# A change to a kernel

A Trainium2 kernel in Tile. Each change is traced through the code before it is run; then its result is given, and at the end why.

## The inputs

From the reference program:

~~~python
D_MODEL = 1024
BATCH = 1
SEQ = 1024
DEPTH = 1
MIX_WIDTH = D_MODEL
CONV_CH = MIX_WIDTH // 2
RWKV_CH = MIX_WIDTH - CONV_CH
RWKV_HEAD = 64
RWKV_HEADS = RWKV_CH // RWKV_HEAD
CONV_WIDTH = 31
LORA_W = 64
LORA_A = 64
LORA_G = 128
RWKV_PROJ = 3 * RWKV_CH + LORA_W + LORA_A + LORA_G
IN_PROJ = 2 * CONV_CH + RWKV_PROJ
RWKV_SPLITS = [RWKV_CH, 2 * RWKV_CH, 3 * RWKV_CH, 3 * RWKV_CH + LORA_W, 3 * RWKV_CH + LORA_W + LORA_A]
PEER_HEADS = 8
PEER_NKEYS = 128
PEER_EXPERTS = PEER_NKEYS * PEER_NKEYS
PEER_DQ = 256
PEER_TOPK = 16
PEER_CHUNK = 128
RMS_EPS = 1e-6
LN_EPS = 1e-5
GN_EPS = 64e-5
kernel_name = 'hymba_conv_rwkv7_peer_adaln_block'
F32 = jnp.float32
_drawn_inputs = setup_inputs
def setup_inputs(seed: int = 0) -> dict:
    key = jax.random.key(seed)
    ks = iter(jax.random.split(key, 32))
    def nrm(shape, scale):
        return scale * jax.random.normal(next(ks), shape, jnp.float32)
    def gain(shape):
        return 1.0 + nrm(shape, 0.02)
    L = DEPTH
    return {
        'x': nrm((BATCH, SEQ, D_MODEL), 1.0),
        'c': nrm((BATCH, D_MODEL), 1.0),
        'ada_w': nrm((L, D_MODEL, 6 * D_MODEL), D_MODEL ** -0.5),
        'ada_b': nrm((L, 6 * D_MODEL), 0.02),
        'norm_mix_g': gain((L, D_MODEL)),
        'w_in': nrm((L, D_MODEL, IN_PROJ), D_MODEL ** -0.5),
        'conv_dw_w': nrm((L, CONV_WIDTH, CONV_CH), CONV_WIDTH ** -0.5),
        'conv_dw_b': nrm((L, CONV_CH), 0.02),
        'conv_ln_w': gain((L, CONV_CH)),
        'conv_ln_b': nrm((L, CONV_CH), 0.02),
        'rwkv_mu': jax.random.uniform(next(ks), (L, RWKV_PROJ), jnp.float32),
        'rwkv_w0': jax.random.uniform(next(ks), (L, RWKV_CH), jnp.float32, -6.0, 1.0),
        'rwkv_w2': nrm((L, LORA_W, RWKV_CH), 0.5 * LORA_W ** -0.5),
        'rwkv_a0': nrm((L, RWKV_CH), 0.1),
        'rwkv_a2': nrm((L, LORA_A, RWKV_CH), 0.5 * LORA_A ** -0.5),
        'rwkv_g2': nrm((L, LORA_G, RWKV_CH), LORA_G ** -0.5),
        'rwkv_k_k': 0.85 + nrm((L, RWKV_CH), 0.02),
        'rwkv_k_a': gain((L, RWKV_CH)),
        'rwkv_r_k': nrm((L, RWKV_HEADS, RWKV_HEAD), 0.1),
        'rwkv_gn_w': gain((L, RWKV_CH)),
        'rwkv_gn_b': nrm((L, RWKV_CH), 0.02),
        'w_out': nrm((L, MIX_WIDTH, D_MODEL), MIX_WIDTH ** -0.5),
        'norm_ffn_g': gain((L, D_MODEL)),
        'peer_w_q': nrm((L, D_MODEL, PEER_HEADS * PEER_DQ), D_MODEL ** -0.5),
        'peer_sub_keys': nrm((L, PEER_HEADS, 2, PEER_NKEYS, PEER_DQ // 2), (PEER_DQ // 2) ** -0.5),
        'peer_u': nrm((L, PEER_EXPERTS, D_MODEL), D_MODEL ** -0.5),
        'peer_v': nrm((L, PEER_EXPERTS, D_MODEL), (PEER_HEADS * PEER_TOPK) ** -0.5),
        'final_g': gain((D_MODEL,)),
    }
def setup_inputs(seed=0):
    import zlib
    import numpy as np
    out = dict(_drawn_inputs(seed))
    spreads = {}
    factors = {'ada_b': 3.018,
     'norm_mix_g': 5.505,
     'conv_dw_b': 64.0,
     'conv_ln_w': 64.0,
     'conv_ln_b': 64.0,
     'rwkv_w2': 18.248,
     'rwkv_a0': 5.381,
     'rwkv_k_k': 24.2,
     'rwkv_k_a': 3.486,
     'rwkv_gn_w': 64.0,
     'rwkv_gn_b': 64.0,
     'norm_ffn_g': 64.0,
     'final_g': 9.455,
     'peer_w_q': 3.251,
     'peer_sub_keys': 3.223,
     'peer_u': 3.934,
     'peer_v': 3.241}
    for name, (base, spread) in spreads.items():
        noise = np.random.default_rng([zlib.crc32(name.encode()), seed]).standard_normal(out[name].shape)
        drawn = base * np.exp(spread * noise) if base else spread * noise
        out[name] = __import__('jax').numpy.asarray(drawn.astype(out[name].dtype))
    for name, factor in factors.items():
        out[name] = (out[name] * factor).astype(out[name].dtype)
    return out
~~~

## The kernel

This version passes the check below. Parts that the changes do not touch are left out, as marked.

~~~python
import math
from contextlib import ExitStack
import concourse.bass as bass
import concourse.tile as tile
from concourse import mybir
from concourse.masks import make_identity
from concourse._compat import with_exitstack
F32 = mybir.dt.float32
F32R = mybir.dt.float32r
I32 = mybir.dt.int32
U32 = mybir.dt.uint32
AF = mybir.ActivationFunctionType
ALU = mybir.AluOpType
AX = mybir.AxisListType
PSUM = bass.MemoryType.PSUM
DRAM = bass.MemoryType.DRAM
T = 1024
D = 1024
KB = D // 128
TAPS = 31
C = 64
NH = 8
TOPK = 16
def _groups():
    out, ends, n = [], [], 0
    for lo, hi in ((0, TOPK // 2), (TOPK // 2, TOPK)):
        for a in range(hi):
            b0, b1 = lo // (a + 1), hi // (a + 1)
            if b0 == b1:
                continue
            if out and len(ends) == (lo > 0) and out[-1][2:] == [b0, b1 - b0] and out[-1][0] + out[-1][1] == a:
                out[-1][1] += 1
            else:
                out.append([a, 1, b0, b1 - b0])
            n += b1 - b0
        ends.append(n)
    return out, ends
GROUPS, (NCAND8, NCAND) = _groups()
RMS_EPS = 1e-6
LN_EPS = 1e-5
GN_EPS = 64e-5
NEG = -3.0e38
ESCALE = -math.exp(-0.5)
COLS = {}
_o = 0
for _n, _w in (("c", 8), ("g_mix", 8), ("g_ffn", 8), ("g_fin", 8), ("mu", 14), ("dw_b", 4), ("ln_w", 4),
               ("ln_b", 4), ("k_k", 4), ("k_a", 4), ("r_k", 4), ("gn_w", 4), ("gn_b", 4), ("a0", 4),
               ("dw_w", 4 * TAPS), ("ada_b", 48)):
    COLS[_n] = (_o, _w)
    _o += _w
NCOL = _o
MACROS = [128, 128, 256, 256, 256]
GATHER = (0, 3, 6, 7)
GE = 4
RUN_EXPERTS = True
BIAS = {('use', 'DVE'): 0.0, ('useg', 'POOL'): 0.0, ('a', 'PE'): 0.0}
DoneDict = dict
ORDER = 'blcdaghy'
ROWS, PSA, CONV = 3, 2, 'vvgg'
HG = (2, 8)
AHEAD = {('fetch', None): 1000, ('use', None): 1000, ('useg', None): 1000, ('b', None): 2500, ('d', None): 2000,
         ('g', None): 2000, ('h', None): 2000, ('c', None): 1500, ('taps', None): 300}
FIRST = {'a': 3000, 'b': 2000, 'l': 1500, 'c': 500, 'd': 1000}
LEAD = 'xs'
HU = 2
SHARE = 4
GVP, GAP = 1.5, 1.5
class Op:
    __slots__ = ("eng", "fn", "a", "k", "outs", "ins", "dur", "lag", "dma")
    def __init__(self, eng, fn, a, k, outs, ins, dur, lag, dma=0.0):
        self.eng, self.fn, self.a, self.k, self.outs, self.ins = eng, fn, a, k, outs, ins
        self.dur, self.lag, self.dma = dur, lag, dma
class Wait:
    __slots__ = ("cond",)
    def __init__(self, cond):
        self.cond = cond
def _free(ap):
    n = 1
    for s in list(ap.shape)[1:]:
        n *= int(s)
    return n
def _isap(x):
    return isinstance(x, bass.AP)
class Eng:
    def __init__(self, name, eng):
        self._n, self._e = name, eng
    def __getattr__(self, m):
        fn = getattr(self._e, m)
        n = self._n
        def make(*a, **k):
            aps = [x for x in a if _isap(x)] + [x for x in k.values() if _isap(x)]
            out = k.get("out", a[0] if a else None)
            outs = [out.name]
            if n == "PE":
                mov = a[2] if len(a) > 2 else k["in_"]
                cols = _free(mov)
                st = a[1]
                cols = max(cols, _free(st))
                if m == "transpose" or (int(st.shape[0]) <= 64 and _free(st) <= 64):
                    dur = cols * 0.85
                elif mov.dtype == F32:
                    dur = cols * 1.68
                else:
                    dur = max(cols * 0.422, 107)
                lag = 330
            elif n == "ACT":
                dur = _free(out) / 1.2 + 93 + 92 * sum(_free(x) == 1 for x in aps if x is not out)
                if any(x.space == PSUM for x in aps):
                    dur -= 44
                lag = 100
# ... lines 111 to 139 left out
class Issue:
# ... lines 141 to 148 left out
        self.by = {}
# ... lines 150 to 154 left out
    def tile(self, pool, shape, dt, name, tag, bufs):
        t = pool.tile(shape, dt, name=name, tag=tag, bufs=bufs)
        ring = self.rings.setdefault((id(pool), tag), [])
        if len(ring) >= bufs:
            old = ring.pop(0)
            self.wr[t.name] = self.ac.get(old, 0.0)
            self.by[t.name] = None
        ring.append(t.name)
        return t
    def start(self, op):
        s = self.free.get(op.eng, 0.0)
        for n in op.ins:
            if self.by.get(n) != op.eng:
                s = max(s, self.wr.get(n, 0.0))
        return s
# ... lines 170 to 236 left out
def block_kernel(ctx, tc, xT, cols, ada_w, w_in, w0, w2a2, g2, w_out, w_q, keysT, peer_uv, peer_uT, outT, dbg=None):
# ... lines 238 to 240 left out
    V, A, PE, G = Eng("DVE", nc.vector), Eng("ACT", nc.scalar), Eng("PE", nc.tensor), Eng("POOL", nc.gpsimd)
    def LD(out, in_):
        nb = _free(out) * 4 * int(out.shape[0])
        return Op("SP", nc.sync.dma_start, (out, in_), {}, [out.name], [in_.name, out.name], 60, 0, dma=nb / 360.0)
    def ST(out, in_):
        nb = _free(out) * 4 * int(out.shape[0])
        return Op("ACT", nc.scalar.dma_start, (out, in_), {}, [out.name], [in_.name, out.name], 60, 0, dma=nb / 360.0)
    def GA(out, src, idx):
        return Op("POOL", nc.gpsimd.indirect_dma_start, (),
                  dict(out=out, out_offset=None, in_=src, in_offset=bass.IndirectOffsetOnAxis(ap=idx, axis=0)),
                  [out.name], [idx.name, out.name], 1050, 0, dma=2920.0)
    const = ctx.enter_context(tc.tile_pool(name="const", bufs=1))
    gat = ctx.enter_context(tc.tile_pool(name="gat", bufs=1))
    dram = ctx.enter_context(tc.tile_pool(name="dram", bufs=1, space=DRAM))
    psumC = ctx.enter_context(tc.tile_pool(name="psumC", bufs=1, space=PSUM))
    sel = ctx.enter_context(tc.tile_pool(name="sel", bufs=1))
    first = ExitStack()
    const1 = first.enter_context(tc.tile_pool(name="const1", bufs=1))
    act = first.enter_context(tc.tile_pool(name="act", bufs=1))
    rw = first.enter_context(tc.tile_pool(name="rw", bufs=1))
    gts = first.enter_context(tc.tile_pool(name="gts", bufs=1))
    psum = first.enter_context(tc.tile_pool(name="psum", bufs=1, space=PSUM))
    psumD = first.enter_context(tc.tile_pool(name="psumD", bufs=1, space=PSUM))
    second = {}
    def tl(pool, shape, name, tag=None, bufs=1, dt=F32):
        return iss.tile(pool, shape, dt, name, tag or name, bufs)
    def pA():
        return tl(psum, [128, 512], "pA", bufs=PSA)
    def pB(shape=(128, 4, 128)):
        return tl(psum, list(shape), "pB", bufs=3)
    def pC():
        return tl(psumC, [128, 512], "pC", bufs=1)
    def pL():
        return tl(psum, [128, 512], "pL", bufs=1)
    def pD():
        return tl(psumD, [128, 512], "pD", bufs=1)
    def pO(n):
        return pC() if n % 2 else tl(second["psum"], [128, 512], "po", bufs=1)
    def dump(name, ap):
        if dbg is not None and name in dbg:
            nc.sync.dma_start(dbg[name], ap)
    NT = sum(MACROS) // 128
    GT_ = [i for i in range(NT) if i in GATHER]
    DT_ = [i for i in range(NT) if i not in GATHER]
    ND = len(DT_)
    NTD = 128 * ND
    WB = 4
    SB = 2
    XB = 3
    CB = {}
    done = DoneDict(x1=0, xblk=0, taps=0, s=0, sused=0, xs=0, yin=0, ymt=0, conv=0, B=0, ym=0, sel=0, ada=0, fetch=0, used=0, lock=0, G=0)
    def soonest(*ways):
        return min(ways, key=lambda w: iss.free.get(w[-2]._n, 0.0) + w[-1])[0]
    def lock():
        return Wait(lambda: not done["lock"])
    vec, gps = nc.vector, nc.gpsimd
    col = const.tile([128, NCOL], F32, name="col")
    nc.sync.dma_start(col, cols)
    def cv(name, i=0, n=None):
        o, w = COLS[name]
        return col[:, o + i:o + i + (w - i if n is None else n)]
    ident = const.tile([128, 128], F32, name="ident")
    make_identity(nc, ident)
    onesD = const.tile([128, 128], F32, name="onesD")
    vec.memset(onesD, 1.0 / D)
    onesC = const1.tile([128, 128], F32, name="onesC")
    vec.memset(onesC, 1.0 / 512)
    oneh = const1.tile([128, 128], F32, name="oneh")
# ... lines 309 to 311 left out
    oneh64 = const1.tile([128, 128], F32, name="oneh64")
    vec.tensor_scalar(oneh64, oneh, 1.0 / 64, None, op0=ALU.mult)
    def select(out, src, pattern, base, cm, op, fill=0.0):
        gps.affine_select(out=out, in_=src, pattern=pattern, base=base, channel_multiplier=cm,
                          compare_op=op, fill=fill)
    MID = C // 2 - 1
    tri = const1.tile([128, 2, 128], F32, name="tri")
    scr = iss.tile(gat, [128, 128], F32, "scr", "row", ROWS)
    scr2 = iss.tile(gat, [128, 128], F32, "scr2", "row", ROWS)
# ... lines 321 to 331 left out
    gmask = const1.tile([128, 2, C], F32, name="gmask")
# ... lines 333 to 339 left out
    idc = const1.tile([128, C], F32, name="idc")
    vec.tensor_copy(idc[0:64], ident[0:64, 0:64])
    vec.tensor_copy(idc[64:128], ident[64:128, 64:128])
    NLEV = int(math.log2(C))
    lmask = const1.tile([128, NLEV, C], I32, name="lmask")
    work = iss.tile(gat, [128, 4, C], I32, "work", "row", ROWS)
# ... lines 346 to 356 left out
    lmaskT = const1.tile([128, NLEV, C], I32, name="lmaskT")
# ... lines 358 to 364 left out
    iota = const.tile([128, 128], F32, name="iota")
    gps.iota(iota, pattern=[[1, 128]], base=0, channel_multiplier=0, allow_small_or_imprecise_dtypes=True)
    w0b = const1.tile([128, 512], F32, name="w0b")
    w2a2_sb = const1.tile([128, 512], F32, name="w2a2_sb")
    g2_sb = const1.tile([128, 512], F32, name="g2_sb")
    epsc = {}
    for i, e in enumerate((RMS_EPS, LN_EPS, GN_EPS)):
        epsc[e] = const.tile([128, 1], F32, name="eps%d" % i)
        vec.memset(epsc[e], e)
    onemu = const1.tile([128, 14], F32, name="onemu")
    vec.tensor_scalar(onemu, cv("mu"), -1.0, 1.0, op0=ALU.mult, op1=ALU.add)
    oneka = const1.tile([128, 4], F32, name="oneka")
# ... lines 377 to 379 left out
    sc_col = const1.tile([128, 8], F32, name="sc_col")
# ... lines 381 to 383 left out
    ones1 = const1.tile([128, 1], F32, name="ones1")
    vec.memset(ones1, 1.0)
    sc_bc = iss.tile(gat, [128, 8, 128], F32, "sc_bc", "u2", 1)
    vec.tensor_copy(sc_bc, sc_col.unsqueeze(2).to_broadcast([128, 8, 128]))
    modc = const.tile([128, 48], F32, name="modc")
    a_mix = const1.tile([128, 8], F32, name="a_mix")
    a_ffn = const.tile([128, 8], F32, name="a_ffn")
    SH1, SC1, GT1, SH2, SC2, GT2 = (modc[:, 8 * i:8 * i + 8] for i in range(6))
    carry = const1.tile([128, 14], F32, name="carry")
    vec.memset(carry, 0.0)
    halo = const1.tile([128, 4, TAPS - 1], F32, name="halo")
    vec.memset(halo, 0.0)
    S = const1.tile([128, 4, 64], F32, name="S")
    vec.memset(S, 0.0)
    def weights(src, wtag):
        wt = []
        for hf in range(2):
            wt.append(tl(act if wtag == "A" else sel, [128, 4, 128], "wt" + wtag, bufs=WB))
            yield LD(wt[hf], src[:, 4 * hf:4 * hf + 4])
        return lambda k: wt[k // 4][:, k % 4, :]
# ... lines 404 to 431 left out
    def rsqrt(out, t, x, eps):
        yield A.activation(out, x, AF.Abs_reciprocal_sqrt, bias=epsc[eps] if eps else 0.0)
        yield V.scalar_tensor_tensor(t, x, eps, out, op0=ALU.add, op1=ALU.mult)
        yield V.scalar_tensor_tensor(t, t, -0.5, out, op0=ALU.mult, op1=ALU.mult)
        yield V.scalar_tensor_tensor(out, t, 1.5, out, op0=ALU.add, op1=ALU.mult)
    def mods(x, acol, shcol, n, pool, tag, ps):
        yield from norm(x, n, pool, tag, ps)
        yield from affine(x, acol, shcol)
    def norm(x, n, pool, tag, ps, wide=None):
        if wide is not None:
            yield A.activation(wide, x, AF.Square)
        for k in range(KB):
            if wide is None:
                sq = tl(pool, [128, n], "sq" + tag)
                yield A.activation(sq, x[:, k, :], AF.Square)
            yield PE.matmul(ps[:, :n], onesD, sq if wide is None else wide[:, k, :], start=k == 0, stop=k == KB - 1)
        rs = tl(sel, [128, n], "rsC", tag="qT") if tag == "C" else tl(pool, [128, n], "rs" + tag)
        sq = tl(pool, [128, n], "sq" + tag)
        yield from rsqrt(rs, sq, ps[:, :n], RMS_EPS)
        kn = 1024 // n
        for k in range(0, KB, kn):
            yield V.tensor_tensor(x[:, k:k + kn, :], x[:, k:k + kn, :],
                                  rs.unsqueeze(1).to_broadcast([128, kn, n]), op=ALU.mult)
    def affine(x, acol, shcol):
        for k in range(KB):
            if shcol is not None:
                yield A.activation(x[:, k, :], x[:, k, :], AF.Identity, scale=acol[:, k:k + 1],
                                   bias=shcol[:, k:k + 1])
            else:
                yield A.activation(x[:, k, :], x[:, k, :], AF.Copy, scale=acol[:, k:k + 1])
    xT_v = xT.rearrange("(k p) t -> p k t", p=128)
    outT_v = outT.rearrange("(k p) t -> p k t", p=128)
    XS, YM, YIN, SC, SEL = {}, {}, {}, {}, {}
# ... lines 465 to 479 left out
        nt, i0 = n // 128, t0 // 128
# ... lines 481 to 490 left out
        def proj(b):
            wt = yield from weights(w_in[b], "A")
            ps = pA()
            for k in range(KB):
                yield PE.matmul(ps[:, :n], wt(k), u[:, k, :], start=k == 0, stop=k == KB - 1)
            return ps[:, :n]
# ... lines 497 to 520 left out
    def stream_l():
        t0 = 0
        for n in MACROS:
            yield from macro_l(t0, n)
            t0 += n
    def macro_l(t0, n):
        nt, i0 = n // 128, t0 // 128
# ... lines 528 to 531 left out
        yield Wait(lambda: done["taps"] == 4 * (t0 // 128) + 4 * nt)
        rs = tl(act, [128, 256], "rsL")[:, :n]
        ps = pL()[:, :n]
        for c in range(4):
            yield PE.matmul(ps, onesC, cb[:, c, :], start=c == 0, stop=c == 3)
        yield A.copy(rs, ps)
        yield V.tensor_tensor(cb, cb, rs.unsqueeze(1).to_broadcast([128, 4, n]), op=ALU.subtract)
        ps = pL()[:, :n]
        for c in range(4):
# ... lines 541 to 543 left out
        sq = tl(act, [128, 256], "sqL")[:, :n]
        yield from rsqrt(rs, sq, ps, LN_EPS)
        yield V.tensor_tensor(cb, cb, rs.unsqueeze(1).to_broadcast([128, 4, n]), op=ALU.mult)
        yield Wait(lambda: done["ymt"] >= i0 + nt)
        for c in range(4):
# ... lines 549 to 556 left out
    def taps_pe(yin, o, c, n):
        ps = pL()[:, :n]
        for j in range(TAPS):
            if j % 2 == 0:
                dg = tl(act, [128, 2, 128], "dg", tag=("sqL", "rsL")[j // 2 % 2])
            yield A.activation(dg[:, j % 2, :], ident, AF.Copy, scale=cv("dw_w", c * TAPS + j, 1))
            if j % 2 or j == TAPS - 1:
                for q in range(j - j % 2, j + 1):
                    yield PE.matmul(ps, dg[:, q % 2, :], yin[:, c, q:q + n], start=q == 0, stop=q == TAPS - 1)
        yield A.activation(o, ps, AF.Identity, bias=cv("dw_b", c, 1))
    def taps_pool(yin, o, c, n):
        yield A.activation(o, yin[:, c, 0:n], AF.Identity, scale=cv("dw_w", c * TAPS, 1), bias=cv("dw_b", c, 1))
        for j in range(1, TAPS):
            t = tl(act, [128, 256], "tap", bufs=2)[:, :n]
            yield A.activation(t, yin[:, c, j:j + n], AF.Copy, scale=cv("dw_w", c * TAPS + j, 1))
            yield G.tensor_tensor(o, o, t, op=ALU.add)
    def taps_dve(yin, o, c, n):
        yield V.tensor_scalar(o, yin[:, c, 0:n], cv("dw_w", c * TAPS, 1), cv("dw_b", c, 1),
                              op0=ALU.mult, op1=ALU.add)
        for j in range(1, TAPS):
            yield V.scalar_tensor_tensor(o, yin[:, c, j:j + n], cv("dw_w", c * TAPS + j, 1), o,
                                         op0=ALU.mult, op1=ALU.add)
    def stream_taps(kind):
        t0 = 0
        for n in MACROS:
            yield Wait(lambda: t0 in CB)
            for c in range(4):
                if CONV[c] == kind:
                    yin, cb = CB[t0]
                    yield from dict(p=taps_pe, g=taps_pool, v=taps_dve)[kind](yin, cb[:, c, :], c, n)
                    done["taps"] += n // 128
            t0 += n
    def stream_y():
        for i in range(NT):
            yield Wait(lambda: done["ym"] >= i - 2)
            YM[i] = tl(act, [128, 8, 128], "ym", bufs=3)
            done["ymt"] = i + 1
    def stream_b():
        for i in range(NT):
            yield from rwkv_tile(i)
            done["B"] = i + 1
    def rt(name, tag=None, shape=(128, 4, 128)):
        return tl(rw, list(shape), name, tag=tag)
    def have(i, n):
        m = sum(1 for k in range(len(MACROS)) if sum(MACROS[:k + 1]) <= 128 * i)
        return lambda: done["xblk"] >= sum(MACROS[:m]) // 128 * 14 + MACROS[m] // 128 * n
    def rwkv_tile(i):
# ... lines 604 to 612 left out
        yield V.tensor_tensor(z, pz, w0b, op=ALU.add)
# ... lines 614 to 616 left out
        yield A.activation(z, z, AF.Tanh, scale=0.5)
        yield V.tensor_scalar(z, z, 0.5, 0.5, op0=ALU.mult, op1=ALU.add)
# ... lines 619 to 621 left out
        P = rt("P", "P")
# ... lines 623 to 646 left out
        yield PE.matmul(pn, oneh, t1, start=True, stop=True)
# ... lines 648 to 657 left out
        yield A.activation(gs, gl, AF.Tanh, scale=0.5)
        yield V.tensor_scalar(gs, gs, 0.5, 0.5, op0=ALU.mult, op1=ALU.add)
        AR = rt("AR", shape=(128, 4, 2, 128))
        BK = rt("BK", shape=(128, 4, 2, 2, C))
        yield V.scalar_tensor_tensor(AR[:, :, 0, :], kk, -1.0, Px, op0=ALU.mult, op1=ALU.mult)
        yield V.tensor_mul(AR[:, :, 1, :], r, P)
        yield V.scalar_tensor_tensor(kk, a, 1.0, kk, op0=ALU.add, op1=ALU.mult)
# ... lines 665 to 668 left out
        MT = rt("MT", "z", (128, NH, C))
        L = rt("L", shape=(128, NH, C))
        GR = rt("GR", shape=(128, 2, NH, C))
# ... lines 672 to 688 left out
        UV = [rt("UV%d" % c, ("Pn", "Px")[c], (128, NH, 64)) for c in range(2)]
# ... lines 690 to 725 left out
        def some():
            for op in extra:
                if op is None:
                    return
                yield op
# ... lines 731 to 733 left out
        TT = rt("TT", shape=(128, NH, C))
        yield A.copy(TT, idc.unsqueeze(1).to_broadcast([128, NH, C]))
        def both(k, p, pT):
            yield V.copy_predicated(Tc, lmask[:, k:k + 1, :].to_broadcast([128, NH, C]), p)
            yield V.copy_predicated(TT, lmaskT[:, k:k + 1, :].to_broadcast([128, NH, C]), pT)
# ... lines 739 to 771 left out
        WT = rt("WT", "k2")
# ... lines 773 to 808 left out
        yield PE.matmul(pm, oneh64, y, start=True, stop=True)
# ... lines 810 to 813 left out
        yield PE.matmul(pv, oneh64, sq, start=True, stop=True)
        rs = rt("yrs", "kk")
        yield from rsqrt(rs, sq, pv, GN_EPS)
        pg = pB()
        for p in range(4):
            yield PE.matmul(pg[:, p, :], g2_sb[:, p * 128:(p + 1) * 128], gs, start=True, stop=True)
        yield V.tensor_mul(y, y, rs)
        for p in range(4):
            yield V.scalar_tensor_tensor(y[:, p, :], y[:, p, :], cv("gn_w", p, 1), bon[:, p, :],
# ... lines 823 to 827 left out
    def stream_c():
        yield Wait(lambda: done["yin"])
        yield from ada_dve(range(4, 12), "C", pC, (sel, [128, 512], "adarow", "qT"))
        yield V.scalar_tensor_tensor(a_ffn, SC2, 1.0, cv("g_ffn"), op0=ALU.add, op1=ALU.mult)
        done["ada"] = 1
        t0 = 0
        for n in MACROS:
            yield from macro_c(t0, n)
            t0 += n
    def macro_c(t0, n):
        nt, i0 = n // 128, t0 // 128
        u2 = tl(sel, [128, 8, 256], "uC")[:, :, :n]
# ... lines 840 to 866 left out
        st = []
        for i in range(nt):
            dump("x1%d" % (t0 + 128 * i), u2[:, :, i * 128:(i + 1) * 128])
            s = dict(x1d=tl(dram, [128, 8, 128], "x1d", bufs=NT))
            if i0 + i in GT_:
                s["u2d"] = tl(dram, [128, 1024], "u2d", bufs=NT)
            yield LD(s["x1d"], u2[:, :, i * 128:(i + 1) * 128])
            st.append(s)
        wide = tl(gat, [128, 2, 8, 128], "sqw2", tag="row", bufs=ROWS)[:, 0] if not t0 and n == 128 else None
        yield from norm(u2, n, sel, "C", pC(), wide)
        yield from affine(u2, a_ffn, SH2)
# ... lines 878 to 884 left out
                        yield LD(u2T[:, :, m:m + 128], u2[:, :, i * 128:(i + 1) * 128])
                        continue
                    for q in range(2):
                        ps = pC()
                        for k in range(4):
                            yield PE.transpose(ps[:, k * 128:(k + 1) * 128], u2[:, q * 4 + k, i * 128:(i + 1) * 128], ident)
                        uh = tl(sel, [128, 512], "uh", tag="qT")
                        yield A.copy(uh, ps)
                        yield LD(st[i]["u2d"][:, q * 512:(q + 1) * 512], uh)
                    st[i]["put"] = 1
            kt = tl(sel, [128, 2, 128], "kt")
            yield LD(kt, keysT[h])
            qT = tl(sel, [128, 2, 256], "qT")
            for j in range(2):
                wt = yield from weights(w_q[2 * h + j], "C")
                ps = pC()[:, :n]
                for k in range(KB):
                    yield PE.matmul(ps, wt(k), u2[:, k, :], start=k == 0, stop=k == KB - 1)
                yield A.copy(qT[:, j, :n], ps)
            for i in range(nt):
                ps = pC()
                for j in range(2):
                    yield PE.matmul(ps[:, j * 128:(j + 1) * 128], qT[:, j, i * 128:(i + 1) * 128], kt[:, j, :],
                                    start=True, stop=True)
                yield Wait(lambda: done["sused"] >= done["s"] - 1)
                s = SC[done["s"]] = tl(sel, [128, 2, 128], "s", bufs=2)
                yield A.copy(s, ps[:, 0:256].rearrange("p (j n) -> p j n", j=2))
                done["s"] += 1
    def stream_d():
        t0 = 0
        for n in MACROS:
            nt, i0 = n // 128, t0 // 128
            t0 += n
            yield Wait(lambda: i0 + nt - 1 in SEL)
            st = [SEL[i0 + i] for i in range(nt)]
            for s in st:
                s.update(sv=tl(sel, [128, NH, 2, TOPK], "sv", bufs=2),
                         si=tl(sel, [128, NH, 2, TOPK], "si", bufs=2, dt=U32))
            hg = HG[min(i0, len(HG) - 1)]
            for h0 in range(0, NH, hg):
                for h in range(h0, h0 + hg):
                    for i in range(nt):
                        k = done["sused"]
                        yield Wait(lambda: done["s"] > k)
                        s = SC.pop(k)
                        for j in range(2):
                            yield from top16(s[:, j, :], st[i]["sv"][:, h, j, :], st[i]["si"][:, h, j, :], 128, 128)
                        done["sused"] += 1
                for i in range(nt):
                    yield from select_experts(st[i], i0 + i, h0, hg)
            for i in range(nt):
                yield from selected(st[i], i0 + i)
                done["sel"] = i0 + i + 1
    def top16(src, vals, idxs, n8, n):
        yield V.max(vals[:, 0:8], src[:, 0:n8])
        yield V.max_index(idxs[:, 0:8], vals[:, 0:8], src[:, 0:n8])
        yield V.match_replace(src[:, 0:n8], vals[:, 0:8], src[:, 0:n8], NEG)
        yield V.max(vals[:, 8:16], src[:, 0:n])
        yield V.max_index(idxs[:, 8:16], vals[:, 8:16], src[:, 0:n])
    def select_experts(st, i, h0, hg):
        hs = slice(h0, h0 + hg)
        sv, si = st["sv"][:, hs], st["si"][:, hs]
        sf = tl(sel, [128, NH, 2, TOPK], "sf", tag="oh", bufs=2)[:, 0:hg]
        yield G.tensor_scalar(sf[:, :, 0, :], si[:, :, 0, :], 128.0, None, op0=ALU.mult)
        yield G.tensor_copy(sf[:, :, 1, :], si[:, :, 1, :])
        cand = tl(sel, [128, NH, NCAND], "cand")
        cidx = tl(sel, [128, NH, NCAND], "cidx")
        for eng, dst, src in ((V, cand, sv), (G, cidx, sf)):
            o = 0
            for a, na, b, nb in GROUPS:
                yield eng.tensor_tensor(dst[:, 0:hg, o:o + na * nb].rearrange("p h (a b) -> p h a b", b=nb),
                                        src[:, :, 0, a:a + na].unsqueeze(3).to_broadcast([128, hg, na, nb]),
                                        src[:, :, 1, b:b + nb].unsqueeze(2).to_broadcast([128, hg, na, nb]),
                                        op=ALU.add)
                o += na * nb
        best = tl(sel, [128, NH, TOPK], "best")
        pos = tl(sel, [128, NH, TOPK], "pos", dt=U32)
        pf = tl(sel, [128, NH, TOPK], "pf")
        ohs = []
        def lookup(h):
            yield G.tensor_copy(pf[:, h, :], pos[:, h, :])
            for q in range(2):
                ks = slice(8 * q, 8 * q + 8)
                nc_ = (NCAND8, NCAND)[q]
                oh = tl(sel, [128, 8, NCAND], "oh", bufs=2)[:, :, 0:nc_]
                yield V.tensor_tensor(oh, pf[:, h, ks].unsqueeze(2).to_broadcast([128, 8, nc_]),
                                      iota[:, 0:nc_].unsqueeze(1).to_broadcast([128, 8, nc_]), op=ALU.is_equal)
                yield G.tensor_tensor(oh, oh, cidx[:, h:h + 1, 0:nc_].to_broadcast([128, 8, nc_]), op=ALU.mult)
                ohs.append((pf[:, h, ks], oh))
        def looked_up():
            while ohs:
                o, oh = ohs.pop(0)
                yield V.tensor_reduce(o, oh, axis=AX.X, op=ALU.add)
        for h in range(hg):
            yield from top16(cand[:, h, :], best[:, h, :], pos[:, h, :], NCAND8, NCAND)
            yield from looked_up()
            yield from lookup(h)
        yield from looked_up()
        pool, nb = (gat, 3) if i in GT_ else (sel, 1)
        if not h0:
            if i in GT_ and RUN_EXPERTS:
                yield Wait(lambda: done["used"] >= 128 * (GT_.index(i) - 2))
            st["gate"] = tl(pool, [128, NH, TOPK], "gate", bufs=nb)
            st["idx"] = [tl(pool, [128, 2, TOPK], "idx%d" % q, bufs=nb, dt=I32) for q in range(4)]
            st["n"] = 0
        for h in range(0, hg, 2):
            yield G.tensor_copy(st["idx"][(h0 + h) // 2], pf[:, h:h + 2, :])
            st["n"] = 16 * (h0 + h + 2)
        gate = st["gate"][:, hs]
        best = best[:, 0:hg]
        yield V.tensor_tensor(gate, best, best[:, :, 0:1].to_broadcast([128, hg, TOPK]), op=ALU.subtract)
        yield A.activation(gate, gate, AF.Exp)
        gsum = tl(sel, [128, NH, 1], "gsum")[:, 0:hg]
        yield V.tensor_reduce(gsum, gate, axis=AX.X, op=ALU.add)
        yield V.reciprocal(gsum, gsum)
        yield V.tensor_tensor(gate, gate, gsum.to_broadcast([128, hg, TOPK]), op=ALU.mult)
        st["gates"] = 16 * (h0 + hg)
    def selected(st, i):
        for q in range(4):
            dump("idx%d_%d" % (128 * i, q), st["idx"][q])
        dump("gate%d" % (128 * i), st["gate"])
        if i in GT_:
            return
        gate = st["gate"]
        yield Wait(lambda: done["G"] >= DT_.index(i) - SB + 1)
        st["selT"] = tl(gts, [128, 3, 128], "selT", bufs=SB)
        ia = tl(sel, [128, 2, 128], "ia", tag="oh", bufs=2, dt=I32)
        for q in range(4):
            idx = st["idx"][q].rearrange("p h k -> p (h k)")
            qs = slice(32 * q, 32 * q + 32)
            yield V.tensor_scalar(ia[:, 0, qs], idx, 7, None, op0=ALU.arith_shift_right)
            yield V.tensor_scalar(ia[:, 1, qs], idx, 127, None, op0=ALU.bitwise_and)
        fa = tl(sel, [128, 2, 128], "fa", tag="oh", bufs=2)
        yield G.tensor_copy(fa, ia)
        yield lock()
        done["lock"] = 1
        ps = pD()
        for j in range(2):
            yield PE.transpose(ps[:, j * 128:(j + 1) * 128], fa[:, j, :], ident)
        yield PE.transpose(ps[:, 256:384], gate.rearrange("p h k -> p (h k)"), ident)
        yield A.copy(st["selT"], ps[:, 0:384].rearrange("p (j t) -> p j t", j=3))
        done["lock"] = 0
    ONE = []
    none = dict(made=[0, 0], used=[0, 0])
    def stream_g():
        for m, i in enumerate(DT_):
            yield Wait(lambda: done["sel"] > i)
            selT = SEL[i]["selT"]
            for ch in range(8):
                late = int(done["yin"] == NT)
                qs = 4 if late else 2
                for t in range(16 * ch, 16 * ch + 16, qs):
                    yield Wait(lambda: none["used"][late] >= none["made"][late] - 1)
                    none["made"][late] += 1
# ... lines 1039 to 1060 left out
    def gates_at(half, e0, e1, n):
        w = 4 * ND * 16
        return Gd[half, :, e0 * w:e1 * w].rearrange("p (g c a) -> p g c a", c=4 * ND, a=16 * n)
    def gates_of(c):
        half, c = divmod(c, 4 * ND)
        for e0, e1, n in ((0, 128, 8),) if not half else ((0, 4, 4), (4, 124, 8), (124, 128, 4)):
            yield gates_at(half, e0, e1, n)[:, :, c, :], e0, e1
    def stream_h():
        for m in range(ND):
            for ch in range(8):
                late = done["yin"] == NT
                if late and ch % 2:
                    stg = tl(act, [128, 128, 16], "stg2", tag="uA")
                else:
                    stg = tl(gts, [128, 128, 16], "stg")
                for q0 in range(0, 16, 4):
# ... lines 1077 to 1089 left out
                    if not late:
                        done["lock"] = 0
                for out, i0, i1 in gates_of(m * 8 + ch):
                    yield ST(out, stg[:, i0:i1, :].rearrange("p (g i) t -> p g (i t)", g=int(out.shape[1])))
    ROW, DOT, USED, U2, UP, X1, FIN = {}, {}, set(), {}, {}, {}, set()
    ENDS = []
    claim = dict(over=0)
    OWN = {}
    def stream_fetch():
        ring = []
        def place():
            return Wait(lambda: len(ring) < ROWS or ring[-ROWS]())
        for m, i in enumerate(GT_):
            for j in range(128):
                n = m * 128 + j
                yield place()
                yield Wait(lambda: i in SEL and SEL[i].get("n", 0) > j)
                ROW[n] = tl(gat, [128, 2048], "row", bufs=ROWS)
                OWN[n] = int(not claim["over"] and n * SHARE % 16 < SHARE)
                ring.append(lambda n=n: n in USED)
                yield GA(ROW[n], peer_uv, SEL[i]["idx"][j // 32][:, j // 16 % 2, j % 16:j % 16 + 1])
                done["fetch"] = n + 1
            if not second:
                yield place()
                X1[m] = tl(gat, [128, 2, 8, 128], "x1", tag="row", bufs=ROWS)
                ring.append(lambda m=m: m in FIN)
                yield LD(X1[m][:, 0], SEL[i]["x1d"])
            done["x1"] = m + 1
    def stream_use():
        for m, i in enumerate(GT_):
            yield Wait(lambda: done["fetch"] > m * 128 and SEL[i].get("put"))
            U2[m] = tl(gat, [128, 1024], "u2")
            yield LD(U2[m], SEL[i]["u2d"])
            for n in range(m * 128, (m + 1) * 128):
# ... lines 1124 to 1126 left out
                if second and m not in UP:
                    UP[m] = tl(second["psum"], [128, 1024], "up")
                    yield A.copy(UP[m], U2[m])
                hj = tl(gat, [128, 1], "hj", bufs=2 * ROWS)
                row = ROW[n][:, 0:1024]
                yield V.tensor_tensor_reduce(row, row, UP.get(m, U2[m]), 1.0, 0.0, ALU.mult, ALU.add, hj)
                DOT[n] = hj
            yield Wait(lambda: all(OWN[n] != 1 for n in range(m * 128, (m + 1) * 128)))
    def stream_useg():
        for n in range(128 * len(GT_)):
            yield Wait(lambda: done["fetch"] > n and n // 128 in U2)
            if not OWN[n]:
                continue
            hj = tl(gat, [128, 1], "hj", bufs=2 * ROWS)
            row = ROW[n][:, 0:1024]
            yield G.tensor_tensor(row, row, U2[n // 128], op=ALU.mult)
            yield A.activation(row, row, AF.Copy, accum_out=hj)
            DOT[n] = hj
            OWN[n] = 2
    def stream_add():
        for m, i in enumerate(GT_):
            acc = None
            for j in range(128):
# ... lines 1150 to 1158 left out
                if acc is None or inp != acc[1]:
                    acc = (tl(second["psum"], [128, 1024], "ap") if inp else second["acc"]() if second and m % 2 else tl(gat, [128, 1024], "acc"), inp)
                if j:
                    yield V.scalar_tensor_tensor(acc[0], row, hj, old[0], op0=ALU.mult, op1=ALU.add)
# ... lines 1163 to 1170 left out
    def tile_end():
# ... lines 1172 to 1191 left out
        for k in range(8):
            yield PE.matmul(ps[:, 0:128], onesD, sq[:, k, :], start=k == 0, stop=k == KB - 1)
        rs = tl(gat, [128, 128], "rsD")
        yield from rsqrt(rs, sq[:, 0, :], ps[:, 0:128], RMS_EPS)
        if not late:
            done["lock"] = 0
        for k in range(8):
            yield V.scalar_tensor_tensor(x1[:, k, :], x1[:, k, :], cv("g_fin", k, 1), rs, op0=ALU.mult, op1=ALU.mult)
            if k % 4 == 3:
                yield LD(outT_v[:, k - 3:k + 1, 128 * i:128 * i + 128], x1[:, k - 3:k + 1])
        FIN.add(m)
    Gd = u2T = None
    if ND:
        Gd = tl(dram, [2, 128, 4 * ND * 2048], "Gd")
        u2T = tl(dram, [128, 8, NTD], "u2T")
    by = dict(b=stream_b, d=stream_d, c=stream_c, a=stream_a, l=stream_l, y=stream_y, g=stream_g, h=stream_h)
    st = {k: by[k]() for k in ORDER if RUN_EXPERTS or k not in "gh"}
    iss.ahead = {(st[k], e): v for (k, e), v in AHEAD.items() if k in st}
    iss.chain = {st[k]: v for k, v in dict(a=lambda: not done["yin"], b=lambda: not done["B"], l=lambda: not done["conv"],
                                           c=lambda: done["s"] < MACROS[0] // 16, d=lambda: not done["sel"]).items()}
    iss.lead = {st["a"]: lambda: not done[LEAD]}
    iss.behind = {st["c"]: lambda: not done["ada"]}
    iss.first = {st[k]: k for k in st}
    iss.bias = {(st[k], e): v for (k, e), v in BIAS.items() if k in st}
    experts = []
    if RUN_EXPERTS:
        experts = [stream_fetch(), stream_add(), stream_use(), stream_useg()]
        iss.ahead.update({(e, k[1]): v for k, v in AHEAD.items() for e, n in zip(experts, ("fetch", "add", "use", "useg")) if n == k[0]})
        iss.bias.update({(experts[1], "DVE"): BIAS["use", "DVE"], (experts[2], "DVE"): BIAS["use", "DVE"], (experts[3], "POOL"): BIAS["useg", "POOL"]})
    taps = [stream_taps(k) for k in "pgv" if k in CONV]
    iss.ahead.update({(t, k[1]): v for k, v in AHEAD.items() for t in taps if k[0] == "taps"})
    i = ORDER.index("l")
    prefix = [st[k] for k in ORDER[:i] if k in st] + taps + [st[k] for k in ORDER[i:] if k in st]
    if not ND or not RUN_EXPERTS:
        iss.go(prefix + experts)
        first.close()
        return
    early = [st[k] for k in "abylgh"] + taps
    iss.go(prefix + experts, until=lambda: all(u in iss.over for u in early) and done["ym"] == NT and not done["lock"])
    claim["over"] = 1
    first.close()
    dn = second["sbuf"] = ctx.enter_context(tc.tile_pool(name="dn", bufs=1))
    psum2 = second["psum"] = ctx.enter_context(tc.tile_pool(name="psum2", bufs=1, space=PSUM))
    NE = 128
    NO = NE // GE * 8
    d = dict(W=0, V=0, H=0, P=0, M=0, C=0, O=0, S=0)
    W_, V_, C_, PH, PO, GT = {}, {}, {}, {}, {}, {}
    HC = 4 * ND
    kinds = dict(gt=([128, HC * 8 * 16], 3, F32), accT=([128, 8, NTD], 1, F32), uh2=([128, 8, NTD], 1, F32R),
                 acc=([128, 1024], 1, F32), v=([128, GE, 256], 2, F32), ul2=([128, 8, NTD], 1, F32R),
                 w=([128, 8, 128], 2, F32), wh=([128, 8, 128], 2, F32R), wl=([128, 8, 128], 2, F32R),
                 vh=([128, GE, 128], 2, F32R), vl=([128, GE, 128], 2, F32R), ch=([128, NTD], GE, F32R),
                 cl=([128, NTD], GE, F32R), rsf=([128, NTD], 1, F32))
    new = {tag: tl(dn, shape, tag, bufs=bufs, dt=dt) for tag, (shape, bufs, dt) in kinds.items()}
    def dt_(tag):
        if tag in new:
            return new.pop(tag)
        shape, bufs, dt = kinds[tag]
        return tl(dn, shape, tag, bufs=bufs, dt=dt)
    second["acc"] = lambda: dt_("acc")
    accT, uh, ul = dt_("accT"), dt_("uh2"), dt_("ul2")
    def stream_du():
        for k in range(KB):
            yield LD(accT[:, k, :], u2T[:, k, :])
            yield A.copy(uh[:, k, :], accT[:, k, :])
            yield V.tensor_tensor(ul[:, k, :], accT[:, k, :], uh[:, k, :], op=ALU.subtract)
        d["U"] = 1
        for e in range(NE):
            w = dt_("w")
            yield LD(w, peer_uT[e])
            yield Wait(lambda: d["H"] >= e - 1)
            wh = dt_("wh")
            wl = dt_("wl")
            yield A.copy(wh, w)
            yield G.tensor_tensor(wl, w, wh, op=ALU.subtract)
            W_[e] = (wh, wl)
            d["W"] = e + 1
    def stream_dv():
        pv = peer_uv[:, 1024:2048].rearrange("(g j e) (q f) -> g q e j f", j=GE, e=128, q=4)
        for n in range(NO):
            if n % 2 == 0:
                v2 = dt_("v")
                yield LD(v2, pv[n // 8, n % 8 // 2])
            v = v2[:, :, n % 2 * 128:n % 2 * 128 + 128]
            yield Wait(lambda: d["O"] >= n - 1)
            vh = dt_("vh")
            vl = dt_("vl")
            yield A.copy(vh, v)
            yield G.tensor_tensor(vl, v, vh, op=ALU.subtract)
            V_[n] = (vh, vl)
            d["V"] = n + 1
    def stream_mm():
        for n in range(NE + 1):
            if n < NE:
                yield Wait(lambda: d["W"] > n and d["P"] >= n - 1)
                wh, wl = W_.pop(n)
                PH[n] = ps = tl(psum2, [128, 512], "ph", bufs=2)[:, :NTD]
                m = 0
                for a, b in ((wh, uh), (wl, uh), (wh, ul)):
                    for k in range(KB):
                        yield PE.matmul(ps, a[:, k, :], b[:, k, :], start=m == 0, stop=m == 3 * KB - 1)
                        m += 1
                d["H"] = n + 1
            if n % GE == 0 and n:
                yield Wait(lambda: d["C"] >= n)
                for o in range(8 * (n // GE - 1), 8 * (n // GE)):
                    yield Wait(lambda: d["V"] > o and d["S"] >= o - 1)
                    vh, vl = V_.pop(o)
                    PO[o] = ps = pO(o)[:, :NTD]
                    m = 0
                    for j in range(GE):
                        ch, cl = C_[n - GE + j]
                        for a, b in ((vh, ch), (vl, ch), (vh, cl)):
                            yield PE.matmul(ps, a[:, j, :], b, start=m == 0, stop=m == 3 * GE - 1)
                            m += 1
                    d["O"] = o + 1
    def stream_dg():
        hc = 4 * ND
        for m in range(NE // 4 + 1):
            half = 1 - m % 2
            e0, e1 = max(4 * (m - 1), 0), min(4 * (m + 1), NE)
            yield Wait(lambda: d["M"] >= 4 * (m - 2))
            gt = dt_("gt")[:, 0:hc * 16 * (e1 - e0)]
            gt = gt.rearrange("p (c j t) -> p c j t", c=hc, t=16)
            yield LD(gt.rearrange("p c j t -> p (c j t)"), gates_at(half, e0, e1, e1 - e0)[:, 0].rearrange("p c a -> p (c a)"))
            for e in range(e0, e1):
                GT[e, half] = gt[:, :, e - e0, :]
            d["G"] = m + 1
    def stream_post():
        for e in range(NE):
            yield Wait(lambda: d["H"] > e and (e, 0) in GT and (e, 1) in GT)
            h = PH.pop(e)
            yield A.activation(h, h, AF.Gelu)
            h4 = h.rearrange("p (c t) -> p c t", t=16)
            for half in range(2):
                hs = slice(half * 4 * ND, (half + 1) * 4 * ND)
                yield V.tensor_tensor(h4[:, hs], h4[:, hs], GT.pop((e, half)), op=ALU.mult)
            d["M"] = e + 1
            yield Wait(lambda: d["O"] >= 8 * (e // GE))
            ch = dt_("ch")
            cl = dt_("cl")
            yield A.copy(ch, h)
            yield V.tensor_tensor(cl, h, ch, op=ALU.subtract)
            C_[e] = (ch, cl)
            d["P"] = d["C"] = e + 1
    def stream_end():
        left = [m for m in range(len(GT_)) if m not in X1]
        for n, m in enumerate(left):
            yield Wait(lambda: ENDS and st["c"] in iss.over and d["H"] >= NE - 28 * (len(left) - 1 - n))
            yield from tile_end()
    def stream_sum():
        x1, ps, sq = None, None, None
        runs = []
        for m, i in enumerate(DT_):
            if m and DT_[m - 1] == i - 1:
                runs[-1][2] += 128
            else:
                runs.append([m * 128, i * 128, 128])
        for n in range(NO):
            kk = n % 8
            if n == NO - 8:
                yield Wait(lambda: d["W"] == NE)
                x1 = [tl(dn, [128, 2, NTD], "x1f", tag=("w", "wh")[q // 2], bufs=2) for q in range(4)]
                for q in range(4):
                    for m, i in enumerate(DT_):
                        yield LD(x1[q][:, :, m * 128:m * 128 + 128], SEL[i]["x1d"][:, 2 * q:2 * q + 2, :])
            yield Wait(lambda: d["O"] > n)
            if n < 8:
                yield V.tensor_copy(accT[:, kk, :], PO.pop(n))
            elif n < NO - 8:
                yield V.tensor_tensor(accT[:, kk, :], accT[:, kk, :], PO.pop(n), op=ALU.add)
            else:
                xk = x1[kk // 2][:, kk % 2, :]
                yield V.tensor_tensor(accT[:, kk, :], accT[:, kk, :], PO.pop(n), op=ALU.add)
                yield V.scalar_tensor_tensor(xk, accT[:, kk, :], GT2[:, kk:kk + 1], xk, op0=ALU.mult, op1=ALU.add)
                if not kk:
                    ps = tl(psum2, [128, 512], "ph", bufs=2)[:, :NTD]
                sq = accT[:, kk, :]
                yield A.activation(sq, xk, AF.Square)
                yield PE.matmul(ps, onesD, sq, start=kk == 0, stop=kk == KB - 1)
            d["S"] = n + 1
        rs = dt_("rsf")
        yield from rsqrt(rs, accT[:, 0, :], ps, RMS_EPS)
        for kk in range(8):
            xk = x1[kk // 2][:, kk % 2, :]
            if kk % 8 in (2, 5):
                yield A.activation(xk, xk, AF.Copy, scale=cv("g_fin", kk, 1))
                yield G.tensor_tensor(xk, xk, rs, op=ALU.mult)
            else:
                yield V.scalar_tensor_tensor(xk, xk, cv("g_fin", kk, 1), rs, op0=ALU.mult, op1=ALU.mult)
            for m, t, w in runs:
                yield LD(outT_v[:, kk, t:t + w], xk[:, m:m + w])
    iss.go(experts + [st["d"], st["c"], stream_mm(), stream_post(), stream_sum(), stream_du(), stream_dg(), stream_dv(), stream_end()])
_ARGS = ["xT", "cols", "ada_w", "w_in", "w0", "w2a2", "g2", "w_out", "w_q", "keysT", "peer_uv", "peer_uT"]
def layout(inputs):
    import numpy as np
    f = {k: np.asarray(v) for k, v in inputs.items()}
    def colv(a, n):
        return a.reshape(n, 128).T
    order = [8 + i for i in range(14)]
    for i in range(4):
        order += [i, 4 + i]
    def blocks(w):
        return w.reshape(8, 128, -1, 128).transpose(2, 1, 0, 3)
    dww = f["conv_dw_w"][0].T.reshape(4, 128, TAPS).transpose(1, 0, 2).reshape(128, 4 * TAPS)
    parts = {
        "c": colv(f["c"][0], 8), "g_mix": colv(f["norm_mix_g"][0], 8), "g_ffn": colv(f["norm_ffn_g"][0], 8),
        "g_fin": colv(f["final_g"], 8), "mu": colv(f["rwkv_mu"][0], 14), "dw_b": colv(f["conv_dw_b"][0], 4),
        "ln_w": colv(f["conv_ln_w"][0], 4), "ln_b": colv(f["conv_ln_b"][0], 4), "k_k": colv(f["rwkv_k_k"][0], 4),
        "k_a": colv(f["rwkv_k_a"][0], 4), "r_k": colv(f["rwkv_r_k"][0], 4), "gn_w": colv(f["rwkv_gn_w"][0], 4),
        "gn_b": colv(f["rwkv_gn_b"][0], 4), "a0": colv(f["rwkv_a0"][0], 4), "dw_w": dww,
        "ada_b": colv(f["ada_b"][0], 48),
    }
    d = {
        "xT": f["x"][0].T,
        "cols": np.concatenate([parts[n] for n in COLS], axis=1),
        "ada_w": f["ada_w"][0].reshape(8, 128, 12, 512).transpose(2, 1, 0, 3),
        "w_in": blocks(f["w_in"][0])[order],
        "w0": f["rwkv_w0"],
        "w2a2": np.concatenate([f["rwkv_w2"][0], f["rwkv_a2"][0]], axis=0),
        "g2": f["rwkv_g2"][0],
        "w_out": blocks(f["w_out"][0]),
        "w_q": blocks(f["peer_w_q"][0]),
        "keysT": f["peer_sub_keys"][0].transpose(0, 3, 1, 2),
        "peer_uv": np.concatenate([f["peer_u"][0], f["peer_v"][0]], axis=1),
        "peer_uT": f["peer_u"][0].reshape(128, 128, 8, 128).transpose(0, 3, 2, 1),
    }
    return {k: np.ascontiguousarray(d[k]) for k in _ARGS}
def kernel(**inputs):
    import numpy as _np
    import concourse.bacc as _bacc
    from concourse.bass_utils import run_bass_kernel_spmd as _run
    nc = _bacc.Bacc("TRN2", target_bir_lowering=False, num_devices=1)
    arrays, args = {}, []
    for name, a in layout(inputs).items():
        arrays[f"in_{name}_dram"] = a
        args.append(nc.dram_tensor(f"in_{name}_dram", a.shape, mybir.dt.from_np(a.dtype), kind="ExternalInput").ap())
    args.append(nc.dram_tensor("out_0_dram", (D, T), F32, kind="ExternalOutput").ap())
# ... lines 1430 to 1434 left out
~~~

## The check

Each version is built for the chip and then run in the instruction-level simulator with its race detector on. The run must end, and the outputs must be finite and agree with the reference within bounds. A version can fail by a data race, a semaphore race, a deadlock, NaN or inf, wrong values, a read of memory that it has not written, or a refusal by the build. The simulator fills memory that was never written with NaN and refuses most reads of bytes that still belong to an earlier tile. Tile gives a tile its slot at its first write; tiles of one tag take their slots in the order in which the code first writes them, while other ready work may be reordered; a deadlock over slots is found when the kernel is built.

## Change 1, to the kernel above

~~~diff
--- before.py
+++ after.py
@@ -57,7 +57,7 @@
 DoneDict = dict
 ORDER = 'blcdaghy'
 ROWS, PSA, CONV = 3, 2, 'vvgg'
-HG = (2, 8)
+HG = (2, 4)
 AHEAD = {('fetch', None): 1000, ('use', None): 1000, ('useg', None): 1000, ('b', None): 2500, ('d', None): 2000,
          ('g', None): 2000, ('h', None): 2000, ('c', None): 1500, ('taps', None): 300}
 FIRST = {'a': 3000, 'b': 2000, 'l': 1500, 'c': 500, 'd': 1000}
@@ -932,9 +932,9 @@
                         done["sused"] += 1
                 for i in range(nt):
                     yield from select_experts(st[i], i0 + i, h0, hg)
-            for i in range(nt):
-                yield from selected(st[i], i0 + i)
-                done["sel"] = i0 + i + 1
+                    if h0 + hg == NH:
+                        yield from selected(st[i], i0 + i)
+                        done["sel"] = i0 + i + 1
     def top16(src, vals, idxs, n8, n):
         yield V.max(vals[:, 0:8], src[:, 0:n8])
         yield V.max_index(idxs[:, 0:8], vals[:, 0:8], src[:, 0:n8])
@@ -980,7 +980,7 @@
             yield from looked_up()
             yield from lookup(h)
         yield from looked_up()
-        pool, nb = (gat, 3) if i in GT_ else (sel, 1)
+        pool, nb = (gat, 3) if i in GT_ else (sel, 2)
         if not h0:
             if i in GT_ and RUN_EXPERTS:
                 yield Wait(lambda: done["used"] >= 128 * (GT_.index(i) - 2))
@@ -1241,7 +1241,7 @@
                  acc=([128, 1024], 1, F32), v=([128, GE, 256], 2, F32), ul2=([128, 8, NTD], 1, F32R),
                  w=([128, 8, 128], 2, F32), wh=([128, 8, 128], 2, F32R), wl=([128, 8, 128], 2, F32R),
                  vh=([128, GE, 128], 2, F32R), vl=([128, GE, 128], 2, F32R), ch=([128, NTD], GE, F32R),
-                 cl=([128, NTD], GE, F32R), rsf=([128, NTD], 1, F32))
+                 cl=([128, NTD], GE, F32R))
     new = {tag: tl(dn, shape, tag, bufs=bufs, dt=dt) for tag, (shape, bufs, dt) in kinds.items()}
     def dt_(tag):
         if tag in new:
@@ -1370,7 +1370,7 @@
                 yield A.activation(sq, xk, AF.Square)
                 yield PE.matmul(ps, onesD, sq, start=kk == 0, stop=kk == KB - 1)
             d["S"] = n + 1
-        rs = dt_("rsf")
+        rs = tl(dn, [128, NTD], "rsf", tag="ch", bufs=GE)
         yield from rsqrt(rs, accT[:, 0, :], ps, RMS_EPS)
         for kk in range(8):
             xk = x1[kk // 2][:, kk % 2, :]
~~~

### Trace

1. The diff, in order.
 - `HG = (2, 8)` becomes `(2, 4)`: this sets the head group of `stream_d`.
 - `selected` and `done["sel"]` move inside the `h0` loop, behind `h0 + hg == NH`. They touch `selT`, `ia`, `fa` (tag `oh`), the `pD` bank and the `lock` flag.
 - `(sel, 1)` becomes `(sel, 2)` for tags `gate` and `idx0..3` of dense tiles.
 - Kind `rsf` leaves `dn`.
 - The final `rs` takes tag `ch`, bufs `GE` = 4.

2. Group loops. `i0` takes 0, 1, 2, 4, 6, so `hg` = 2, 4, 4, 4, 4. `range(0, 8, 4)` gives h0 = 0 and 4. In the first macro h0 = 0, 2, 4, 6. `h0 + hg == NH` is true exactly once per tile: 6+2 in the first macro, 4+4 in the others. `selected` therefore runs once per tile, and `done["sel"]` still rises 1, 2, ..., 8.

3. Do scores arrive in the same order? `stream_c` makes `s` per head, then per tile. `stream_d` pops `k = done["sused"]` with h outer and i inner. For tiles 4 and 5, h0=0 pops eight entries and h0=4 pops eight more, in the same sequence. The producer may be one ahead through `done["sused"] >= done["s"] - 1`, which matches two `s` slots. While selection runs in the middle, the producer pauses. Selection needs no further score, so no cycle forms here.

4. Half-tile indices. At h0=4, `for h in range(0, hg, 2)` writes `idx[(4+0)//2]` = idx[2] and `idx[(4+2)//2]` = idx[3]. `n` becomes 96, then 128. At h0=0 it writes idx[0] and idx[1], with n = 32, then 64. `cand`, `cidx` and `pf` are filled for local heads 0..3 and read only for 0..3. `sv` and `si` are sliced by `hs` = heads already through `top16`. No unwritten head is read. `gate[:, hs]` covers heads 0-3, then 4-7, so `selected` reads a full gate.

5. Question: two dense tiles of one macro now hold partial gates together; is there a slot cycle? Tiles 4 and 5 are both dense. At h0=0 the code writes gate(4), then gate(5); at h0=4 it returns to gate(4). With one slot, gate(5) would wait on the release of gate(4), whose later writes stand behind it. The new `(sel, 2)` gives both a slot. Dense order is 1, 2, 4, 5: tile 4 takes the slot of 1, and tile 5 that of 2. Both older tiles were last read in their own `selected`, which was issued earlier. Tags `idx2` and `idx3` are allocated at h0=0 but first written at h0=4, tile 4 before tile 5, in the same order for both. This closes on `nb` = 2.

6. Macro with tiles 2 and 3: tile 2 is in `sel`, tile 3 in `gat` with 3 slots. Tile 3's wait is `used >= 128 * (1 - 2)`, already true.

7. Macro with tiles 6 and 7, `GT_` indices 2 and 3. Gather gates run 0, 3, 6, 7, so tile 7 takes the slot of tile 0. Its wait is `done["used"] >= 128`. That wait now stands before the second half of tile 6. Could tile 0's use depend on tile 6's second half? Fetch takes tile 0's 128 rows once `n` = 128, long since set. The row ring needs only `n in USED` of earlier rows, and `stream_use` needs `put` of tile 0. Even if fetch had reached tile 6 and stopped at j = 64, it would already be past tile 0. The printed waits lead backwards only. The lines of `stream_add` that raise `used` are left out. Closed by the ring `len(ring) < ROWS or ring[-ROWS]()`.

8. Partial gates of tile 6: `st["gates"]` is 64, then 128. The first macro already produces it in pieces of 32, and `st["n"]` is compared as `> j` per row. Writes to heads 4-7 touch other bytes than reads of heads 0-3, and Tile orders any overlap within a tile. The consumer's wait on `gates` is left out.

9. `selected` moved before the next tile's second half. For tile 4 the wait is `done["G"] >= 2 - 2 + 1` = 1: stream g must finish tile 1, which needs `sel > 1`, set by the second macro. For tile 5 it is G >= 2; stream g needs `sel > 2`, and sel = 3 is set after tile 2. Neither needs tile 5's own selection. `SEL[i]["selT"]` exists before `done["sel"]` is raised, since `selected` is exhausted first. `selT` has two slots and `G` bounds them. The insides of `stream_g` are left out, but its printed entry wait is met.

10. Tag `oh`, 2 slots. New order inside h0=4: sf(4), the oh's of tile 4, ia(4), fa(4), then sf(5), and so on. Last accesses: sf by the `cidx` adds, the oh's by `tensor_reduce` in `looked_up()`, ia by the `fa` copy, fa by two transposes. All are issued before the next user two places on. In `lookup`, two oh's per head are drained by `looked_up` before the next head's pair. `ia` and `fa` are 1024 B each, under the 8·50·4 = 1600 B of `oh`. No cycle.

11. Lock and phase end. `done["lock"]` is taken and cleared inside one `selected`, with the same `pD` use. The first phase ends only when g and h are over, so `selT` of tile 5 must exist before `first.close()`. After that only tiles 6 and 7 can remain, and `selected` returns at `if i in GT_` before touching `gts` or `pD`. Closed.

12. `rs` in tag `ch`. Slots hold ch[124..127] at the end; rs is the 129th allocation and takes the slot of ch[124]. It is allocated after `d["O"] > 255`, so the last matmuls reading ch[124] are issued and Tile makes the `Abs_reciprocal_sqrt` write wait on them. No later `ch` exists, as `stream_post` finished at e=127. Size is 512·4 = 2048 B, equal to a ch slot. Type F32 is the default, as `rsf` had, and rs feeds no matmul. No unwritten read: `rsqrt` writes `out` first. The `new` dict no longer has `rsf`, and no printed `dt_("rsf")` remains.

13. Space, second phase, visible lines, bytes per partition. `dn` before: gt 24576, accT/uh2/ul2 49152, acc 4096, v 8192, w/wh/wl 24576, vh/vl 8192, ch/cl 16384, rsf 2048 = 137216; after: 135168. `sel` grows by gate 512 + idx 4·128 = 1024. Visible `const` is about 2788, `gat` about 36376, `sel` before about 35616. The total before is about 211996 and after about 210972, against about 208 KiB usable, as the Trainium skill's SBUF page gives. Net is -1024, so what fitted still fits. The unseen part is unchanged.

14. Space, first phase: +1024 with nothing released. `act`, `rw` and parts of `gts` are left out, so the total cannot be formed. It remains the open risk for a build refusal.

15. Weighing. No order, slot or index fault follows from the printed lines. The riskiest new access is the second live dense gate (tiles 4 and 5), closed by `(sel, 2)`; next is tile 7's gate wait ahead of tile 6's second half, closed because tile 0's work needs nothing later. The remaining doubt is 1 KiB in the first phase and the unseen consumers of `done["sel"]`. The forecast is that the version passes.

Verdict before the run: it passes the check (chance of passing: 86 in 100).

### Result

The version passed the check.

## Why change 1 passed

A near version deadlocked:

~~~text
DeadlockException: Deadlock detected!
Tile gate_14986 (needed by I-14997, InstTensorTensor from kernel.py::180) is waiting for a slot of tag 'gate' (without tag= or offset=, a tile's tag is its name) of pool 'sel' (bufs=1); all of that tag's slots are held by gate_14177.
Tile idx0_14987 (needed by I-14994, InstTensorCopy from kernel.py::180) is waiting for a slot of tag 'idx0' (without tag= or offset=, a tile's tag is its name) of pool 'sel' (bufs=1); all of that tag's slots are held by idx0_14178.
[cut]
~~~

From that version to this one:

~~~diff
--- before.py
+++ after.py
@@ -981,5 +981,5 @@
             yield from lookup(h)
         yield from looked_up()
-        pool, nb = (gat, 3) if i in GT_ else (sel, 1)
+        pool, nb = (gat, 3) if i in GT_ else (sel, 2)
         if not h0:
             if i in GT_ and RUN_EXPERTS:
@@ -1242,5 +1242,5 @@
                  w=([128, 8, 128], 2, F32), wh=([128, 8, 128], 2, F32R), wl=([128, 8, 128], 2, F32R),
                  vh=([128, GE, 128], 2, F32R), vl=([128, GE, 128], 2, F32R), ch=([128, NTD], GE, F32R),
-                 cl=([128, NTD], GE, F32R), rsf=([128, NTD], 1, F32))
+                 cl=([128, NTD], GE, F32R))
     new = {tag: tl(dn, shape, tag, bufs=bufs, dt=dt) for tag, (shape, bufs, dt) in kinds.items()}
     def dt_(tag):
@@ -1371,5 +1371,5 @@
                 yield PE.matmul(ps, onesD, sq, start=kk == 0, stop=kk == KB - 1)
             d["S"] = n + 1
-        rs = dt_("rsf")
+        rs = tl(dn, [128, NTD], "rsf", tag="ch", bufs=GE)
         yield from rsqrt(rs, accT[:, 0, :], ps, RMS_EPS)
         for kk in range(8):
~~~

The easiest break was the dense pair of one macro, tiles 4 and 5. With `hg` = 4 both write half a gate before tile 4 returns for heads 4 to 7. `pool, nb = (gat, 3) if i in GT_ else (sel, 2)` gives each its slot.

The near version had `(sel, 1)`. Its message has `gate_14986` and `idx0_14987` waiting while `gate_14177` and `idx0_14178` hold the only slots, likely tiles 5 and 4. By the code, tile 5's first `tensor_tensor` on `gate` must read its `best`, and its `tensor_copy` on idx0 its `pf`. Tags `best` and `pf` have one slot each, which tile 4's second half needs before its last writes to `gate` and idx2. So the cycle closes.

With `HG = (2, 8)` one slot was enough: tile 4's gate was complete, and only `selected`, which needs nothing of tile 5's gate, stood before its release.

The added slots cost 1024 B. On the visible sum, keeping `rsf` would give 211996 + 1024 = 213020 B against about 212,800; that variant was not run. The `ch` slot taken by `rs` is free because `d["O"]` has passed 255. The rule is slot release after the last access, from the message and the code.

On a chip. No chip run of this version is shown, and a pass in the simulator leaves that open.

The trace in hindsight. Step 5 decided it: it asked for the slot cycle of tiles 4 and 5 and closed it on `nb` = 2. It says only that tile 4's later writes "stand behind it"; the link through the single `best` and `pf` slots is not spelled out. Step 13's sums recount correctly, yet it did not test whether the second slot would fit without dropping `rsf`: about 200 B over on the visible lines.

Step 7's ring remark holds for tile 0's rows; later places can also depend on `m in FIN`. Steps 7, 8 and 9 leaned on left-out lines of `stream_add` and `stream_g`. The result settles those for the simulator, as well as the first-phase space left open in step 14.

To carry over. When a per-tile selection is split into head groups with the tiles inside, count how many of a macro's tiles hold a part-filled `gate` and `idx` at once, and follow the single-slot scratch tags the second half needs. Add up where the extra slots' bytes come from.
